# A change to a kernel

A Trainium2 kernel in raw Bass. Each change is traced through the code before it is run; then its result is given, and at the end why.

## The inputs

From the reference program:

~~~python
D_MODEL = 1024
BATCH = 1
SEQ = 1024
DEPTH = 1
DEC_BATCH = 8
DEC_SEQ = 1
PAST_LEN = 2048
PAGE_SIZE = 128
N_HEADS = 8
KV_HEADS = 2
HEADS_PER_GROUP = N_HEADS // KV_HEADS
HEAD_DIM = 64
Q_DIM = N_HEADS * HEAD_DIM
KV_DIM = KV_HEADS * HEAD_DIM
CMP_LEN = 32
CMP_STRIDE = 16
CMP_HID = 2 * HEAD_DIM
SEL_LEN = 64
N_SEL_BLOCKS = 16
WINDOW = 512
Q_BLOCK = 128
GM_GROUPS = 4
GM_CHUNK = 128
GM_DIM = D_MODEL // 2
GM_GROUP_DIM = GM_DIM // GM_GROUPS
D_FF = -(-8 * D_MODEL // (3 * 256)) * 256
PLE_DIM = 256
N_BUCKETS = 32
MAX_DISTANCE = 128
EPS = 1e-6
NEG_INF = -1e30
FORCE_SCORE = 1e6
IN_DIM = Q_DIM + 6 * KV_DIM + 3 * N_HEADS + 2 * GM_DIM + 2 * D_MODEL
kernel_name = 'nsa_gmlp_parallel_hybrid_step'
~~~

The reference program's inputs, by name, type and shape:

~~~text
x_prompt: float32 [1, 1024, 1024]
x_sample: float32 [8, 1, 1024]
cache_cmp_kv: float32 [1, 160, 128, 2, 2, 64]
cache_slc_kv: float32 [1, 160, 128, 2, 2, 64]
state_win_kv: float32 [1, 8, 512, 2, 2, 64]
page_table: int32 [8, 16]
p_prompt: float32 [1, 1, 1024, 256]
p_sample: float32 [1, 8, 1, 256]
rel_bias: float32 [32, 8]
ln_mix_pre: float32 [1, 1024]
w_in: float32 [1, 1024, 4376]
cmp_pe_k: float32 [1, 32, 64]
cmp_w1_k: float32 [1, 2048, 128]
cmp_w2_k: float32 [1, 128, 64]
cmp_pe_v: float32 [1, 32, 64]
cmp_w1_v: float32 [1, 2048, 128]
cmp_w2_v: float32 [1, 128, 64]
gm_ln_g: float32 [1, 512]
gm_ln_b: float32 [1, 512]
gm_ws: float32 [1, 4, 128, 128]
gm_bs: float32 [1, 4, 128]
w_branch_nsa: float32 [1, 512, 1024]
w_branch_gm: float32 [1, 512, 1024]
w_out: float32 [1, 1024, 1024]
ln_mix_post: float32 [1, 1024]
ln_ffn_pre: float32 [1, 1024]
w_ffn_gate: float32 [1, 1024, 2816]
w_ffn_up: float32 [1, 1024, 2816]
w_ffn_down: float32 [1, 2816, 1024]
ln_ffn_post: float32 [1, 1024]
w_ple: float32 [1, 256, 1024]
w_ple_gate: float32 [1, 1024, 1024]
ln_ple_post: float32 [1, 1024]
~~~

## The kernel

This version passes the check below. Parts that the changes do not touch are left out, as marked.

~~~python
import itertools
from contextlib import ExitStack
import concourse.bass as bass
from concourse import mybir
F32 = mybir.dt.float32
F32R = mybir.dt.float32r
I32 = mybir.dt.int32
ALU = mybir.AluOpType
ACT = mybir.ActivationFunctionType
AX = mybir.AxisListType.X
P = 128
D = 1024
T = 1024
B = 8
N = T + B
# ... lines 16 to 35 left out
OH_ALL = OH_SLC + 2048
def tokens(ap):
    return ap.rearrange("p (n w) -> p n w", n=NT)
def chunks(ap, n):
    return ap.rearrange("p (c t) -> p c t", c=n)
class Core:
    pass
class Stage:
    def __init__(self, k, name):
        self.k, self.name, self.stack, self.mine = k, name, ExitStack(), []
    def __enter__(self):
        self.stack.__enter__()
        return self
    def sems(self, names):
        new = [self.k.nc.alloc_semaphore(f"{self.name}_{n}") for n in names.split()]
        self.mine += new
        return new
    def psum(self, what, shape):
        return self.stack.enter_context(self.k.nc.psum_tensor(f"{self.name}_{what}", shape, F32))
    def block(self):
        return self.stack.enter_context(self.k.nc.Block())
    def __exit__(self, *a):
        self.stack.__exit__(*a)
        self.k.used += self.mine
def build(nc, g, out, scratch, kept):
    with ExitStack() as ctx:
        k = Core()
        k.nc, k.g, k.out, k.scratch, k.kept = nc, g, out, scratch, kept
        def sb(name, shape, dt=F32):
            return ctx.enter_context(nc.sbuf_tensor(name, shape, dt))
        base = -(-nc.sbuf_base // 32) * 32
        sizes = {"X": DC * N, "H": DC * N, "Z": 21360, "W": 2048, "CW": 4096, "E": 5632}
        sb("slab", [P, sum(sizes.values()) + 8])
        start, at = {}, base
        for n, words in sizes.items():
            start[n] = at
            at += 4 * words
        def place(name, region, shape, dt=F32, skip=0):
            return nc.alloc_sbuf_tensor_at(name, shape, dt, offset=start[region] + 4 * skip)
        k.X = place("X", "X", [P, DC, N])
        k.HL = place("HL", "X", [P, DC, N], F32R)
        k.Hr = place("Hr", "H", [P, DC * N])
        k.HH = place("HH", "H", [P, DC, N], F32R)
        k.Z = place("Z", "Z", [P, 21360])
        k.AH = place("AH", "Z", [P, FP, N], F32R)
        k.AL = place("AL", "Z", [P, FP, N], F32R, FP * N)
        k.XL = place("XL", "Z", [P, DC, N], F32R)
        k.W = place("W", "W", [P, 2, DC, P])
        k.CW = place("CW", "CW", [P, 4096])
        k.WS = place("WS", "CW", [P, 2, 2, DC, P], F32R)
        k.E = place("E", "E", [P, 5632])
        k.WB = place("WB", "E", [P, 2, 4, P], F32R, 4 * N)
        k.BH = place("BH", "Z", [P, 4, N], F32R, 8 * N)
        k.OGL = place("OGL", "Z", [P, 4, N], F32R, 13104)
        k.ONL = place("ONL", "Z", [P, 4, N], F32R, 17232)
        k.first_in = ctx.enter_context(nc.semaphore("first_in"))
        k.R1 = sb("R1", [P, N])
        k.ident = sb("ident", [P, P])
        k.ones = sb("ones", [P, P])
        k.gains = sb("gains", [P, 5, DC])
# ... lines 96 to 101 stand in the diff
        k.tiny = sb("tiny", [P, 16])
        k.tiny2 = sb("tiny2", [P, 8])
        k.KCS = sb("KCS", [P, 3, HD], F32R)
        k.KH = place("KH", "W", [P, 2, 2, T], F32R)
        k.KL = place("KL", "W", [P, 2, T], F32R, 4096)
        k.QT = place("QT", "H", [P, 2, 2, 2, P], F32R, 7168)
        k.QZ = sb("QZ", [P, 2, 2, 2, P], F32R)
        k.kvtok = k.Z[:, 0:9 * KV].rearrange("p (t f) -> p t f", f=KV)
        o = 9 * KV
        k.Q = chunks(k.Z[:, o:o + 4 * N], 4)
        k.KT3 = chunks(k.Z[:, o + 3 * N:o + 6 * N], 3)
        o += 4 * N
        k.KT = chunks(k.Z[:, o:o + 2 * N], 2)
        o += 2 * N
        k.OG = chunks(k.Z[:, o:o + 4 * N], 4)
        o += 4 * N
        k.ON = chunks(k.Z[:, o:o + 4 * N], 4)
        k.ONr = k.Z[:, o:o + 4 * N]
        k.XA = chunks(k.Z[:, o - 4 * N:o + 4 * N], 8)
        k.MT = chunks(k.Z[:, 0:8 * N], 8)
        k.MX = chunks(k.Z[:, 8 * N:16 * N], 8)
        k.F = chunks(k.Z[:, 2 * FP * N:(2 * FP + 8) * N], 8)
        k.sq = chunks(k.E[:, 2 * N:4 * N], 2)
        k.ssq = k.E[:, 4 * N:5 * N]
        k.wfull = [ctx.enter_context(nc.semaphore(f"weights_full_{i}")) for i in range(2)]
        k.wcount = [0, 0]
        k.vtok = k.E[:, 0:9 * GM].rearrange("p (t f) -> p t f", f=GM)
        k.KC = k.E[:, 0:9 * P].rearrange("p (b n) -> p b n", b=9)
        k.VC = k.E[:, 9 * P:18 * P].rearrange("p (b n) -> p b n", b=9)
        k.cmp_past = [k.ONr[:, 0:4096], k.Hr[:, 0:4096]]
        k.w1 = k.CW[:].rearrange("p (kv c m) -> p kv c m", kv=2, c=16)
        k.cmp_gathered = [ctx.enter_context(nc.semaphore(f"cmp_gathered_{i}")) for i in range(2)]
        k.w1_in = ctx.enter_context(nc.semaphore("w1_in"))
        k.kv_stored = ctx.enter_context(nc.semaphore("kv_stored"))
        xr = k.X[:].rearrange("p c t -> p (c t)")
        k.past = [x[:, 4096 * i:4096 * (i + 1)] for x in (xr, k.Hr) for i in range(2)]
        k.gathered = [ctx.enter_context(nc.semaphore(f"gathered_{i}")) for i in range(4)]
        k.NB = k.E[:, 2304:4352].rearrange("p (h j) -> p h j", h=H)
        k.BC = k.E[:, 4352:5304].rearrange("p (h m) -> p h m", h=H)
        k.WM = sb("WM", [P, P])
        k.att_in = ctx.enter_context(nc.semaphore("att_in"))
        k.rows_stored = ctx.enter_context(nc.semaphore("rows_stored"))
        k.prompt_in = ctx.enter_context(nc.semaphore("prompt_in"))
        k.used = []
        load_x(k)
        project(k)
        compress(k)
        forget_semaphores(k)
        sample_attention(k)
        prompt_attention(k)
        forget_semaphores(k)
        merge(k)
        out_projection(k)
        ffn(k)
        ple(k)
        store_y(k)
def load_x(k):
    nc, g = k.nc, k.g
    with Stage(k, "load") as st:
        xtok = k.Z[:, 0:9 * D].rearrange("p (t f) -> p t f", f=D)
        ps = st.psum("ps", [P, 3, 1024])
        tb = st.psum("tb", [P, 2, 512])
        x_in = st.sems(" ".join(f"x_in_{t}" for t in range(9)))
        gains_turned, gains_out, near_in, repeated, row_done, row_out, pid_done, eye_in, const_in, ones_set, transposed, copied_even, copied_odd, rel_in, rel_sub, pid_in, pid_mul, squared = st.sems(
# ... lines 166 to 275 left out
class SquareSum:
    def __init__(self, k, st):
        self.k = k
        self.go, self.squared, self.summed = st.sems("ssq_go ssq_squared ssq_summed")
# ... lines 280 to 292 left out
def norm_stage(k, name, src, residual=None, onto=None, spill=False, known=False):
    nc = k.nc
    with Stage(k, name) as st:
        ps = st.psum("ps", [P, NT, 512])
        squared, summed, mean, inverse, root, scaled, added_pool, added, spilled = st.sems(
# ... lines 298 to 306 left out
        def _(sp):
            if spill:
                sp.dma_start(k.kept, k.X[:].rearrange("p c t -> p (c t)")).then_inc(spilled, 16)
# ... lines 310 to 364 left out
class NormSplit:
    def __init__(self, k, st, gain, rstd):
        self.k, self.gain, self.rstd = k, gain, rstd
        self.scaled, self.hi_done, self.lo_done = st.sems("h_scaled h_hi h_lo")
# ... lines 369 to 388 left out
class GainSplit:
    def __init__(self, k, st, gain, src):
        self.k, self.gain, self.src = k, gain, src
        self.hi_done, self.lo_done = st.sems("h_hi h_lo")
# ... lines 393 to 412 left out
class RowRoot:
    def __init__(self, k, st, name):
        self.k = k
        self.rs = k.tiny[:, 0:9]
        self.cleared, self.mean, self.inverse, self.rooted = st.sems(" ".join(f"{name}_{x}" for x in ("cleared", "mean", "inverse", "rooted")))
    def clear(self, dve):
        self.k.nc.vector.memset(self.rs[:, TT:TT + 1], 1.0).then_inc(self.cleared, 1)
    def vector(self, dve, ps):
        nc = self.k.nc
        dve.wait_ge(self.cleared, 1)
# ... lines 423 to 451 left out
def project(k):
    nc, g, out, w = k.nc, k.g, k.out, k.g["w_in"]
    NG = 4
    with Stage(k, "proj") as st:
        acc = st.psum("acc", [P, 2, NT, 512])
        tp = st.psum("tp", [P, 2, 512])
        mm_done, acc_free, acted, tr_done, tp_free, hi_done, split_done, split_half, inverse, rooted, spilled, samples_copied = st.sems(
            "mm_done acc_free acted tr_done tp_free hi_done split_done split_half inverse rooted spilled samples_copied")
        gm_in, w_turned, w_masked, stats, norm, v_ready, biased, gated, smp_t, smp, v_stored = st.sems(
            "gm_in w_turned w_masked stats norm v_ready biased gated smp_t smp v_stored")
# ... lines 462 to 496 left out
        def _(sp):
            sp.dma_start(k.kept, k.Z[:, 13104:21360]).then_inc(spilled, 16)
# ... lines 499 to 684 left out
        def _(dve):
# ... lines 686 to 757 left out
            for u in range(at["q", 0], len(users)):
# ... lines 759 to 762 left out
                if users[u] == ("gm", 1):
                    dve.wait_ge(smp_t, 1)
                    for q in range(NG):
                        nc.vector.tensor_scalar(vs[:, q, :], tp[:, 1, q * B:(q + 1) * B], w00[:, q:q + 1], bs[:, q, 0:1],
                                                ALU.mult, ALU.add).then_inc(biased, 1)
                    dve.wait_ge(biased, NG)
# ... lines 769 to 782 left out
        to = k.E[:, 2048 * i:2048 * (i + 1)].rearrange("p (s r d) -> p s r d", s=2, r=16)
# ... lines 784 to 787 left out
def compress(k):
    nc, g = k.nc, k.g
    with Stage(k, "cmp") as st:
# ... lines 791 to 793 left out
        regrouped_k, regrouped_v, w2_in, w2_cleared, pe_copied, tr_done, tp_copied, pre_done, silu_done, kv_done, kv_copied, vc_cleared = st.sems(
# ... lines 795 to 944 left out
def sample_attention(k):
    nc, g = k.nc, k.g
    R = B * H
    with Stage(k, "smp") as st:
# ... lines 949 to 951 left out
        win_in = st.sems(" ".join(f"win_in_{j}" for j in range(4)))
        nb_in, cmp_set, bc_set, edge, keys_hi, keys_lo, keys_lo1, before_in, cleared, placed, qs_placed, q_ready, wide, gate_rows, gp_turned, group_out, scored_cmp, negated, exped_cmp, inverted_cmp, scaled, turned_cmp, turned_out, imp1, imp1_out, imp, imp_out, ranked, spread, mask_out, gates_done, gates_out, new_done, new_out = st.sems(
            "nb_in cmp_set bc_set edge keys_hi keys_lo keys_lo1 before_in cleared placed qs_placed q_ready wide gate_rows gp_turned group_out scored_cmp negated exped_cmp inverted_cmp scaled turned_cmp turned_out "
            "imp1 imp1_out imp imp_out ranked spread mask_out gates_done gates_out new_done new_out")
        win_done, turned, act_copied, dve_copied, self_done, scored, minimum, win_min, exped, selves, totals, pv_done, o_part, o_turned, o_done, zeroed = st.sems(
            "win_done turned act_copied dve_copied self_done scored minimum win_min exped selves totals pv_done o_part o_turned o_done zeroed")
# ... lines 958 to 973 left out
        on = [k.ONr[:, N * i:N * i + 1024] for i in range(4)]
# ... lines 975 to 988 left out
        before = on[1][0:R, 592:856]
# ... lines 990 to 1007 left out
        copied = {"act": act_copied, "dve": dve_copied}
# ... lines 1009 to 1013 left out
        def _(sp):
# ... lines 1015 to 1017 left out
            for b in range(B):
                if b == 4:
                    sp.wait_ge(pv_done, 1)
# ... lines 1021 to 1028 left out
        def _(pool):
            gather_past(k, pool, 3)
            for b in range(4, B):
                pool.wait_ge(pv_done, 1)
# ... lines 1033 to 1038 left out
            pool.wait_ge(pv_done, 2)
# ... lines 1040 to 1051 left out
        def _(pe):
# ... lines 1053 to 1098 left out
            def values(i, x):
# ... lines 1100 to 1108 left out
                if x == 3:
                    last.then_inc(pv_done, 1)
# ... lines 1111 to 1126 left out
            pe.wait_ge(q_ready, 2)
# ... lines 1128 to 1185 left out
        def _(act):
            def copy(dst, src):
                return nc.scalar.activation(dst, src, ACT.Copy)
            def keys_here(i, some):
                for q, j in some:
                    if copier[("keys", i, q, j)][0] == "act":
                        copy_keys(act, copy, act_copied, i, q, j)
            act.wait_ge(cleared, 2)
            for i in range(2):
                own = slice(i * HD, (i + 1) * HD)
                nc.scalar.activation(QM[own, :, 4 * i:4 * i + 4], k.Q[own, :, T:N].rearrange("p c b -> p b c"), ACT.Copy,
                                     scale=-1.0).then_inc(q_ready, 1)
# ... lines 1198 to 1232 left out
        def _(dve):
# ... lines 1234 to 1240 left out
            nc.vector.memset(padded, 0.0).then_inc(cleared, 1)
            nc.vector.memset(GP4, 0.0).then_inc(cleared, 1)
            dve.wait_ge(k.sel_in, 7 * 16)
            dve.wait_ge(cleared, 2)
# ... lines 1245 to 1259 left out
            dve.wait_ge(cleared, 2)
# ... lines 1261 to 1293 left out
            def keys_here(i, some):
                for q, j in some:
                    if copier[("keys", i, q, j)][0] == "dve":
                        copy_keys(dve, nc.vector.tensor_copy, dve_copied, i, q, j)
# ... lines 1298 to 1317 left out
            for i in range(2):
                keys_here(i, units[i][0:8])
                dve.wait_ge(self_done, i + 1)
                if i:
                    dve.wait_ge(selves, 2)
                nc.vector.tensor_copy(selfs, misc[:, 384:386]).then_inc(minimum, 1)
                for q in range(5):
                    if q < 3:
                        keys_here(i, units[i][8 + 4 * q:12 + 4 * q])
                    if q < 4:
                        selected_minimum(i, q)
                dve.wait_ge(scored, 5 * i + 5)
                nc.vector.tensor_reduce(nm[:, 1:2], sc[:, 4, :], AX, ALU.min).then_inc(win_min, 1)
                dve.wait_ge(win_min, 2 * i + 1)
                nc.vector.tensor_tensor(nm[:, 1:2], nm[:, 1:2], selfs[:, 1:2], ALU.min).then_inc(win_min, 1)
                for x in (4, 0, 1, 2, 3):
                    u = ("p", i, x, 0)
                    dve.wait_ge(turned, uses.index(u) + 1)
                    nc.vector.tensor_copy(PT[:, 4 * x:4 * x + 4], tp[:, uses.index(u) % 2, :]
                                          .rearrange("p (c j h) -> p c j h", c=4, j=4)[:, :, :, 0:H]).then_inc(dve_copied, 1)
                dve.wait_ge(exped, 3 * i + 3)
                dve.wait_ge(selves, 2 * i + 2)
                nc.vector.tensor_reduce(total, lay.rearrange("p (r x) -> p r x", r=2), AX, ALU.add).then_inc(totals, 1)
                dve.wait_ge(totals, 3 * i + 1)
                nc.vector.reciprocal(F, total).then_inc(totals, 1)
                dve.wait_ge(totals, 3 * i + 2)
                nc.vector.tensor_tensor(F, F, gates[:, i, 1:3], ALU.mult).then_inc(totals, 1)
                dve.wait_ge(totals, 3 * i + 3)
                if i:
                    dve.wait_ge(keys_hi, 3)
                    nc.vector.tensor_tensor(k.KL[g1_], k.KT[g1_, :, 0:T], k.KH[g1_, 1].bitcast(F32), ALU.subtract).then_inc(keys_lo1, 1)
                dve.wait_ge(new_out, 1)
                dve.wait_ge(pv_done, i + 1)
                a, b_ = VR[:, i, 0, :], VR[:, i, 1, :]
                nc.vector.scalar_tensor_tensor(out=a, in0=a, scalar=lay[:, 2:3], in1=misc[:, 0:P], op0=ALU.mult, op1=ALU.add).then_inc(o_part, 1)
                nc.vector.scalar_tensor_tensor(out=b_, in0=b_, scalar=lay[:, 5:6], in1=misc[:, P:2 * P], op0=ALU.mult, op1=ALU.add).then_inc(o_part, 1)
                nc.vector.tensor_scalar(OH, misc[:, 2 * P:3 * P], gates[:, i, 0:1], None, ALU.mult).then_inc(o_part, 1)
                dve.wait_ge(o_part, 5 * i + 3)
                nc.vector.scalar_tensor_tensor(out=OH, in0=a, scalar=F[:, 0:1], in1=OH, op0=ALU.mult, op1=ALU.add).then_inc(o_part, 1)
                dve.wait_ge(o_part, 5 * i + 4)
                nc.vector.scalar_tensor_tensor(out=OH, in0=b_, scalar=F[:, 1:2], in1=OH, op0=ALU.mult, op1=ALU.add).then_inc(o_part, 1)
                dve.wait_ge(o_turned, i + 1)
                for gr in range(2):
                    h0 = slice(gr * HD, (gr + 1) * HD)
                    nc.vector.tensor_copy(k.ON[h0, :, T + 4 * i:T + 4 * i + 4],
                                          misc[h0, 0:P].rearrange("p (j x) -> p x j", j=4)[:, 4 * gr:4 * gr + 4, :]).then_inc(o_done, 1)
                if i == 0:
                    attention_constants()
            dve.wait_ge(keys_lo1, 1)
            dve.wait_ge(cmp_set, 7)
            dve.wait_ge(edge, 2)
            dve.wait_ge(o_done, 4)
            dve.wait_ge(gates_out, 2)
            dve.wait_ge(group_out, 1)
def prompt_attention(k):
    nc = k.nc
    S = 8 * TT
    with Stage(k, "att") as st:
        sS = st.psum("slc", [P, 1024])
# ... lines 1377 to 1384 stand in the diff
        QT = k.QT
        small = k.tiny
        nm = [small[:, 0:3], small[:, 3:6]]
        l = [small[:, 6:9], small[:, 9:12], small[:, 12:15]]
        li = [k.tiny2[:, 0:3], k.tiny2[:, 3:6]]
        lo = [k.tiny2[:, 6:7], k.tiny2[:, 7:8]]
        plan, ng, g0, copier = [], [], [], []
        counts = {"act": 0, "dve": 0}
        for small in range(TT // 2):
            for c, t, gr in itertools.product(range(4), (small, TT - 1 - small), range(2)):
                    wb = list(range(max(0, t - 4), t + 1))
                    plan.append((t, c, gr, wb))
                    g0.append(len(copier))
                    ng.append(-(-(t + 1 + len(wb) + 1) // 4))
                    for q in range(ng[-1]):
                        who = "dve" if q == ng[-1] - 1 else "act"
                        counts[who] += 1
                        copier.append((who, counts[who]))
        copied = {"act": act_copied, "dve": dve_copied}
        S0 = [512 * gr if t < 4 else 0 for t, c, gr, wb in plan]
        W0 = [512 * gr if t < 3 else 0 for t, c, gr, wb in plan]
        CMP = [W0[s] + (448 if plan[s][0] < 3 else 640) for s in range(S)]
        def blocks(s):
            t, c, gr, wb = plan[s]
            return [P * j for j in range(t + 1)] + [1024 + P * j for j in range(len(wb))] + [1664]
        def turned(s, j):
            if s % 4 < 3:
                return flat[s % 4][:, j * P:(j + 1) * P]
            return k.kvtok[:, j % 8, (j // 8) * P:(j // 8 + 1) * P]
        def turned_group(s, q, m):
            if s % 4 < 3:
                return flat[s % 4][:, 512 * q:512 * q + m * P].rearrange("p (j n) -> p j n", n=P)
            return k.kvtok[:, 4 * (q % 2):4 * (q % 2) + m, P * (q // 2):P * (q // 2 + 1)]
        def evacuate(s, q):
            m = min(4, len(blocks(s)) - 4 * q)
            bank = (g0[s] + q) % 3
            return turned_group(s, q, m), tp[:, bank, 0:m * P].rearrange("p (j n) -> p j n", n=P)
# ... lines 1422 to 1436 stand in the diff
                _, c, gr, _ = plan[s]
                return k.QT[:, (s // 4) % 2, (s // 2) % 2, gr, :], k.QZ[:, (s // 4) % 2, (s // 2) % 2, gr, :]
            def selected_scores(s):
                t, c, gr, wb = plan[s]
                q, q_own = queries(s)
                if s % 4 == 0:
                    pe.wait_ge(q_ready, 4 * (s // 4) + 4)
                free = s - 1 if S0[s] else s
                if free > 0:
                    pe.wait_ge(exp_s, free)
                w = (t + 1) * P
                for a in range(0, w, 512):
                    e = min(w, a + 512)
                    o = sS[:, S0[s] + a:S0[s] + e]
                    nc.tensor.matmul(o, q, k.KH[:, gr, 0, a:e], start=True, stop=False)
                    last = nc.tensor.matmul(o, q_own, k.KL[:, 0, a:e], start=False, stop=True)
                last.then_inc(scored_s, 1)
            def window_scores(s):
                t, c, gr, wb = plan[s]
                q, q_own = queries(s)
                free = s - 1 if W0[s] else s
                if free > 0:
                    pe.wait_ge(exp_w, free)
                w, k0 = len(wb) * P, wb[0] * P
                for a in range(0, w, 512):
                    e = min(w, a + 512)
                    o = sW[:, W0[s] + a:W0[s] + e]
                    nc.tensor.matmul(o, q, k.KH[:, gr, 1, k0 + a:k0 + e], start=True, stop=False)
                    nc.tensor.matmul(o, q_own, k.KL[:, 1, k0 + a:k0 + e], start=False, stop=True)
                o = sW[:, CMP[s]:CMP[s] + HD]
                nc.tensor.matmul(o, q, k.KCS[:, gr, :], start=True, stop=False)
                nc.tensor.matmul(o, q_own, k.KCS[:, 2, :], start=False, stop=True).then_inc(scored_w, 1)
            def turns(s):
                t, c, gr, wb = plan[s]
                cols = blocks(s)
                for q in range(ng[s]):
                    g = g0[s] + q
                    need = 1 + (4 * q + 3 > t) + (4 * q + 3 > t + len(wb))
                    pe.wait_ge(p_ready, 3 * s + need)
                    if g >= 3:
                        who, n = copier[g - 3]
                        pe.wait_ge(copied[who], n)
                    for j, a in enumerate(cols[4 * q:4 * q + 4]):
                        last = nc.tensor.transpose(tp[:, g % 3, j * P:(j + 1) * P], PR[s % 3][:, a:a + P], k.ident[:])
                    last.then_inc(pt_done, 1)
            def products(p, half):
                t, c, _, wb = plan[2 * p]
                keys = [(b, 384) for b in range(t + 1)] + [(b, 640) for b in wb]
                n = len(keys) + 1
                span = range(0, n // 2) if half == 0 else range(n // 2, n)
                for q in range(span[0] // 4, span[-1] // 4 + 1):
                    who, m = copier[g0[2 * p + 1] + q]
                    pe.wait_ge(copied[who], m)
                if half == 0 and p:
                    pe.wait_ge(o_copied, p)
                for j, gr in [(j, gr) for j in span for gr in range(2)]:
                    o = op[gr * HD:(gr + 1) * HD, 0:P]
                    if j < n - 1:
                        b, f = keys[j]
                        last = nc.tensor.matmul(o, k.kvtok[:, b, f + gr * HD:f + (gr + 1) * HD], turned(2 * p + gr, j),
                                                start=(j == 0), stop=False)
                    else:
                        last = nc.tensor.matmul(o, k.VC[:, 8, gr * HD:(gr + 1) * HD], turned(2 * p + gr, j),
                                                start=False, stop=True)
                if half == 1:
                    last.then_inc(pv_done, 1)
            pe.wait_ge(cleared, 4)
            for s in range(S + 4):
                if s < S:
                    selected_scores(s)
                if 2 <= s < S + 2:
# ... lines 1508 to 1515 stand in the diff
                t, c, gr, wb = plan[s]
                if s >= 3:
                    act.wait_ge(pt_done, g0[s - 2])
                pr, b, w = PR[s % 3], s % 2, (t + 1) * P
                act.wait_ge(neg_s, s + 1)
                nc.scalar.activation(pr[:, 0:w], sS[:, S0[s]:S0[s] + w], ACT.Exp, bias=nm[b][:, 0:1], scale=-1.0,
                                     accum_out=l[s % 3][:, 0:1]).then_inc(exp_s, 1)
            def window_exps(s):
                t, c, gr, wb = plan[s]
                pr, b, w = PR[s % 3], s % 2, len(wb) * P
                act.wait_ge(neg_w, 2 * s + 2)
                nc.scalar.activation(pr[:, 1024:1024 + w], sW[:, W0[s]:W0[s] + w], ACT.Exp, bias=nm[b][:, 1:2], scale=-1.0,
                                     accum_out=l[s % 3][:, 1:2])
                nc.scalar.activation(pr[:, 1664:1664 + NCP], sW[:, CMP[s]:CMP[s] + NCP], ACT.Exp, bias=nm[b][:, 2:3], scale=-1.0,
                                     accum_out=l[s % 3][:, 2:3]).then_inc(exp_w, 1)
            def copies(s):
                for q in range(ng[s]):
                    if copier[g0[s] + q][0] == "act":
                        act.wait_ge(pt_done, g0[s] + q + 1)
                        if s >= 4:
                            act.wait_ge(pv_done, s // 2 - 1)
                        dst, src = evacuate(s, q)
                        nc.scalar.activation(dst, src, ACT.Copy).then_inc(act_copied, 1)
            def output(p):
                t, c, _, _ = plan[2 * p]
                act.wait_ge(pv_done, p + 1)
                nc.scalar.activation(k.ON[:, c, t * P:(t + 1) * P], op[:, 0:P], ACT.Copy).then_inc(o_copied, 1)
            act.wait_ge(cleared, 3)
            for s in range(S + 5):
                if s % 2 == 0 and s >= 6:
                    output((s - 6) // 2)
                if 2 <= s < S + 2:
                    copies(s - 2)
                if s < S:
                    selected_exps(s)
                    window_exps(s)
        @block.gpsimd
        def _(pool):
            for s in range(S):
                t, c, gr, wb = plan[s]
                h = c + 4 * gr
                for j, (a, w, ready) in enumerate(((0, (t + 1) * P, factor_s), (1024, len(wb) * P, factor_w), (1664, NCP, factor_w))):
                    r = (j + 1) % 3
                    x = PR[s % 3][:, a:a + w]
                    pool.wait_ge(ready, s + 1)
                    nc.gpsimd.tensor_scalar(x, x, li[s % 2][:, j:j + 1], k.gtok[:, t, 3 * h + r:3 * h + r + 1], ALU.mult, ALU.mult).then_inc(p_ready, 1)
        @block.vector
        def _(dve):
            def queries(i):
                t, c = plan[4 * i][0:2]
                q = k.Q[:, c, 0:T].rearrange("p (t n) -> p t n", n=P)[:, t:TT - t:TT - 1 - 2 * t, :]
                if i >= 2:
                    dve.wait_ge(scored_w, 4 * (i - 1))
                for gr in range(2):
                    own = slice(gr * HD, (gr + 1) * HD)
                    nc.vector.tensor_scalar(QT[own, i % 2, :, gr, :], q[own], -1.0, None, ALU.mult).then_inc(q_hi, 1)
                for gr in range(2):
                    own, other = slice(gr * HD, (gr + 1) * HD), slice((1 - gr) * HD, (2 - gr) * HD)
                    dve.wait_ge(q_hi, 2 * i + gr + 1)
                    nc.vector.scalar_tensor_tensor(out=QT[other, i % 2, :, gr, :], in0=q[own], scalar=-1.0,
                                                   in1=QT[own, i % 2, :, gr, :].bitcast(F32), op0=ALU.mult,
                                                   op1=ALU.subtract).then_inc(q_ready, 1)
                    nc.vector.tensor_copy(k.QZ[own, i % 2, :, gr, :], QT[own, i % 2, :, gr, :].bitcast(F32)).then_inc(q_ready, 1)
            done = [0]
            def selected_minima(s):
# ... lines 1581 to 1584 left out
                dve.wait_ge(scored_s, s + 1)
                w, top = (t + 1) * P, 3.0e38
                if w > near:
                    nc.vector.tensor_reduce(nm[b][:, 0:1], sS[:, S0[s]:S0[s] + w - near], AX, ALU.min).then_inc(biased, 1)
                    done[0] += 1
                    dve.wait_ge(biased, done[0])
                    top = nm[b][:, 0:1]
                x = sS[:, S0[s] + w - near:S0[s] + w]
                nc.vector.tensor_tensor_reduce(out=x, in0=x, in1=nb, scale=1.0, scalar=top, op0=ALU.add, op1=ALU.min,
                                               accum_out=nm[b][:, 0:1]).then_inc(neg_s, 1)
            def window_minima(s):
# ... lines 1596 to 1600 left out
                dve.wait_ge(scored_w, s + 1)
                w, top, far = len(wb) * P, 3.0e38, 0
                if len(wb) == 5:
                    x, far = sW[:, 0:P], P
                    nc.vector.tensor_tensor_reduce(out=x, in0=x, in1=k.WM[:], scale=1.0, scalar=top, op0=ALU.add, op1=ALU.min,
                                                   accum_out=nm[b][:, 1:2]).then_inc(biased, 1)
                    done[0] += 1
                if w - near > far:
                    nc.vector.tensor_reduce(lo[b], sW[:, w0 + far:w0 + w - near], AX, ALU.min).then_inc(biased, 1)
# ... lines 1610 to 1612 left out
                nc.vector.tensor_tensor_reduce(out=x, in0=x, in1=k.BC[:, h, a:a + NCP], scale=1.0, scalar=3.0e38, op0=ALU.add,
                                               op1=ALU.min, accum_out=nm[b][:, 2:3]).then_inc(neg_w, 1)
                if w - near > far:
                    dve.wait_ge(biased, done[0])
                    top = lo[b]
                    if far:
                        nc.vector.tensor_tensor(lo[b], lo[b], nm[b][:, 1:2], ALU.min).then_inc(biased, 1)
                        done[0] += 1
                        dve.wait_ge(biased, done[0])
                x = sW[:, w0 + w - near:w0 + w]
                nc.vector.tensor_tensor_reduce(out=x, in0=x, in1=nb, scale=1.0, scalar=top, op0=ALU.add, op1=ALU.min,
                                               accum_out=nm[b][:, 1:2]).then_inc(neg_w, 1)
            def selected_inverse(s):
                dve.wait_ge(exp_s, s + 1)
                if s >= 2:
                    dve.wait_ge(p_ready, 3 * s - 5)
                nc.vector.reciprocal(li[s % 2][:, 0:1], l[s % 3][:, 0:1]).then_inc(factor_s, 1)
            def window_inverses(s):
                dve.wait_ge(exp_w, s + 1)
                if s >= 2:
                    dve.wait_ge(p_ready, 3 * s - 3)
                nc.vector.reciprocal(li[s % 2][:, 1:3], l[s % 3][:, 1:3]).then_inc(factor_w, 1)
            def copies(s):
                for q in range(ng[s]):
                    if copier[g0[s] + q][0] == "dve":
                        dve.wait_ge(pt_done, g0[s] + q + 1)
                        if s >= 4:
                            dve.wait_ge(pv_done, s // 2 - 1)
                        dst, src = evacuate(s, q)
                        nc.vector.tensor_copy(dst, src).then_inc(dve_copied, 1)
            for b in range(3):
                nc.vector.memset(PR[b][:, 1664:1792], 0.0).then_inc(cleared, 1)
            nc.vector.memset(k.QZ[:].bitcast(F32), 0.0).then_inc(cleared, 1)
            dve.wait_ge(cleared, 4)
# ... lines 1647 to 1660 left out
def merge(k):
    nc, g, w = k.nc, k.g, k.g["w_in"]
    with Stage(k, "merge") as st:
        acc = st.psum("acc", [P, 2, NT, 512])
        gates_done, branch_done, scaled, sig, gated, merged, hi_done, split_half, split_done, bw_hi, bw_done, b_hi, b_lo = st.sems(
# ... lines 1666 to 1687 left out
                    sp.wait_ge(bw_done, u)
                if j == 0:
                    for gr in range(2):
                        sp.dma_start(k.W[gr * HD:(gr + 1) * HD, 1, 0:4, :], nsa[gr][:, :, m * P:(m + 1) * P]).then_inc(k.wfull[1], 16)
                else:
                    sp.dma_start(k.W[:, 1, 0:4, :], weight(g["w_branch_gm"], m * P)).then_inc(k.wfull[1], 16)
            sp.wait_ge(split_done, 16)
            sp.dma_start(k.W[:, 0, 0:8, :], weight(g["w_out"], 0)).then_inc(k.wfull[0], 16)
        @block.tensor
        def _(pe):
            for u, (j, m) in enumerate(tiles):
                if u == 0:
                    pe.wait_ge(split_half, 1)
                    split_tile(k, acc, 0, 0, k.HH, k.HL, 4, more=True, wait=(pe, h.lo_done))
                    pe.wait_ge(split_done, 1)
                    split_tile(k, acc, 0, 0, k.HH, k.HL, DC, first=4, wait=(pe, h.lo_done)).then_inc(gates_done, 1)
                else:
                    pe.wait_ge(split_done, u + 1)
                    pe.wait_ge(scaled, u)
                    split_tile(k, acc, 0, u % 2, k.HH, k.HL, DC).then_inc(gates_done, 1)
                pe.wait_ge(bw_done, u + 1)
                if u:
                    pe.wait_ge(gated, u)
                for c in range(4):
                    if m == 0:
                        pe.wait_ge(b_lo, 4 * (1 - j) + c + 1)
                    for part, src in ((0, k.BH), (0, low[j]), (1, k.BH)):
                        for n in range(NT):
                            last = nc.tensor.matmul(acc[:, 1, n, 0:NW], k.WB[:, part, c, :], src[:, c, n * NW:(n + 1) * NW],
                                                    start=(c == 0 and part == 0 and src is k.BH), stop=(c == 3 and part == 1))
                last.then_inc(branch_done, 1)
        @block.gpsimd
        def _(pool):
            pool.wait_ge(k.first_in, 32)
            for b in range(2):
                c = slice(4 * b, 4 * b + 4)
                nc.gpsimd.tensor_copy(k.WS[:, 0, 0, c, :], first_gate[:, c, :]).then_inc(hi_done, 1)
                pool.wait_ge(hi_done, b + 1)
                nc.gpsimd.tensor_tensor(k.WS[:, 0, 1, c, :], first_gate[:, c, :], k.WS[:, 0, 0, c, :].bitcast(F32),
                                        ALU.subtract).then_inc(split_half if b == 0 else split_done, 1)
            branch = [0]
            for u, (j, m) in enumerate(tiles):
                if u:
                    pool.wait_ge(k.wfull[0], base[0] + 16 * u)
                    if u >= 2:
                        pool.wait_ge(gates_done, u - 1)
                    split_weights(k, pool, 0, u % 2, DC, hi_done, u + 1, split_done)
                    branch[0] += 32 if j == 0 else 16
                    pool.wait_ge(k.wfull[1], base[1] + branch[0])
                    pool.wait_ge(branch_done, u)
                wb = k.W[:, 1, 0:4, :] if u else first_branch
                nc.gpsimd.tensor_copy(k.WB[:, 0], wb).then_inc(bw_hi, 1)
                pool.wait_ge(bw_hi, u + 1)
                nc.gpsimd.tensor_tensor(k.WB[:, 1], wb, k.WB[:, 0].bitcast(F32), ALU.subtract).then_inc(bw_done, 1)
            pool.wait_ge(k.wfull[0], base[0] + 16 * 16)
            pool.wait_ge(gates_done, 15)
            split_weights(k, pool, 0, 0, DC, hi_done, 17, split_done)
        @block.scalar
        def _(act):
            def high(j):
# ... lines 1748 to 1753 stand in the diff
                if u == 8:
                    act.wait_ge(branch_done, 8)
                    high(0)
                act.wait_ge(scaled, u + 1)
                nc.scalar.activation(SA[:, u % 2, :], SA[:, u % 2, :], ACT.Sigmoid).then_inc(sig, 1)
        @block.vector
        def _(dve):
            def lows(j):
                for c in range(4):
# ... lines 1763 to 1768 stand in the diff
                dve.wait_ge(gates_done, u + 1)
                if u >= 2:
                    dve.wait_ge(gated, u - 1)
                nc.vector.tensor_tensor(tokens(SA[:, u % 2, :]), acc[:, 0, :, 0:NW], tokens(k.R1[:]), ALU.mult).then_inc(scaled, 1)
                if u == 8:
                    lows(0)
                dve.wait_ge(sig, u + 1)
                dve.wait_ge(branch_done, u + 1)
                if j == 1:
                    nc.vector.tensor_tensor(tokens(k.MT[:, m, :]), tokens(SA[:, u % 2, :]), acc[:, 1, :, 0:NW], ALU.mult).then_inc(gated, 1)
                else:
                    if m >= 2:
                        dve.wait_ge(merged, m - 1)
                    nc.vector.tensor_tensor(tokens(TM[:, u % 2, :]), tokens(SA[:, u % 2, :]), acc[:, 1, :, 0:NW], ALU.mult).then_inc(gated, 1)
                    dve.wait_ge(gated, u + 1)
                    nc.vector.tensor_tensor(k.MT[:, m, :], k.MT[:, m, :], TM[:, u % 2, :], ALU.add).then_inc(merged, 1)
            dve.wait_ge(merged, 8)
def one(ap, m):
    return tokens(ap[:, bass.ds(m, 1), :].rearrange("p a t -> p (a t)"))
def out_projection(k):
    nc, g = k.nc, k.g
    with Stage(k, "out") as st:
        acc = st.psum("acc", [P, 2, NT, 512])
        mm_done, acc_free, hi_done, split_done, m_hi, m_lo, x_back = st.sems(
            "mm_done acc_free hi_done split_done m_hi m_lo x_back")
        squares = SquareSum(k, st)
        base = list(k.wcount)
        k.wcount[0] += 3 * 16
        k.wcount[1] += 4 * 16
        block = st.block()
        @block.sync
        def _(sp):
            for m in range(1, 8):
                if m >= 3:
                    sp.wait_ge(split_done, m - 2)
                sp.dma_start(k.W[:, m % 2, :, :], weight(g["w_out"], m * P)).then_inc(k.wfull[m % 2], 16)
            sp.wait_ge(m_lo, DC)
            sp.dma_start(k.Z[:, 0:DC * N], k.kept).then_inc(x_back, 16)
            sp.wait_ge(x_back, 16)
        @block.gpsimd
        def _(pool):
            for m in range(1, 8):
                pool.wait_ge(k.wfull[m % 2], base[m % 2] + 16 * ((m + 1) // 2 if m % 2 else m // 2))
                if m >= 2:
                    pool.wait_ge(mm_done, m - 1)
                split_weights(k, pool, m % 2, m % 2, DC, hi_done, m - 1, split_done)
        @block.tensor
        def _(pe):
            for m in range(8):
                if m:
                    pe.wait_ge(split_done, m)
                if m >= 2:
                    pe.wait_ge(acc_free, m - 1)
                split_tile(k, acc, m % 2, m % 2, k.HH, k.HL, DC, wait=(pe, m_lo) if m == 0 else None).then_inc(mm_done, 1)
        @block.scalar
        def _(act):
            for c in range(DC):
                nc.scalar.activation(k.HH[:, c, :], k.MT[:, c, :], ACT.Copy).then_inc(m_hi, 1)
            for m in range(8):
                act.wait_ge(mm_done, m + 1)
# ... lines 1829 to 1840 left out
def ffn(k):
    nc, g = k.nc, k.g
    with Stage(k, "ffn") as st:
        acc = st.psum("acc", [P, 2, NT, 512])
        aux = st.psum("aux", [P, 2, 512])
        gate_done, up_done, silu_done, gated, down_done, acc_free, hi_done, split_done, slot_ok, a_hi, a_lo, x_back, scaled, rescaled, spread, mixed, x_new, squared2, summed2, r_copied, spilled, zeroed = st.sems(
            "gate_done up_done silu_done gated down_done acc_free hi_done split_done slot_ok a_hi a_lo x_back scaled rescaled spread mixed x_new squared2 summed2 r_copied spilled zeroed")
# ... lines 1848 to 1865 left out
        def _(sp):
# ... lines 1867 to 1877 left out
            sp.dma_start(k.X[:].rearrange("p c t -> p (c t)"), k.kept).then_inc(x_back, 16)
            sp.wait_ge(x_back, 16)
# ... lines 1880 to 1956 left out
        def _(act):
# ... lines 1958 to 1966 left out
            act.dma_start(k.kept, k.Z[:, 0:DC * N]).then_inc(spilled, 16)
# ... lines 1968 to 2036 left out
def ple(k):
    nc, g = k.nc, k.g
    with Stage(k, "ple") as st:
        acc = st.psum("acc", [P, 2, NT, 512])
        tp = st.psum("tp", [P, 2, 512])
        p_in, tr_done, tr_copied, gate_done, e_done, sig, gated, hi_done, split_done, slot_ok, spread, mixed, x_new, x_hi, x_lo, scaled = st.sems(
# ... lines 2043 to 2141 left out
def store_y(k):
    nc = k.nc
    with Stage(k, "store") as st:
        ps = st.psum("ps", [P, 2, 2, 1024])
        turned, scaled, summed, stores = st.sems("turned scaled summed stores")
# ... lines 2147 to 2246 left out
def kernel(**inputs):
# ... lines 2248 to 2261 left out
    kept = nc.dram_tensor("kept_x", (128, 8 * 1032), _mybir.dt.float32, kind="Internal").ap()
    build(nc, g, out, scratch, kept)
    r = _run(nc, [arrays], core_ids=[0])
    return tuple(_np.asarray(r.results[0][f"out_{n}"]).reshape(full) for n, _, full in _OUTS)
~~~

## The check

Each version is built for the chip and then run in the instruction-level simulator with its race detector on. The run must end, and the outputs must be finite and agree with the reference within bounds. A version can fail by a data race, a semaphore race, a deadlock, NaN or inf, wrong values, a read of memory that it has not written, or a refusal by the build. The simulator fills memory that was never written with NaN and refuses most reads of bytes that still belong to an earlier tile.

## Change 1, to the kernel above

~~~diff
--- before.py
+++ after.py
@@ -96,6 +96,7 @@
         k.gtok = sb("gtok", [P, TT, 24])
         k.gfm = sb("gfm", [24, B])
         k.sel = sb("sel", [P, 496])
+        k.x_back = ctx.enter_context(nc.semaphore("x_back"))
         k.sel_in = ctx.enter_context(nc.semaphore("sel_in"))
         k.pid = sb("pid", [P, B], I32)
         k.relb = sb("relb", [33, H])
@@ -1377,8 +1378,8 @@
         sW = st.psum("win", [P, 1024])
         tp = st.psum("tp", [P, 3, 512])
         op = st.psum("op", [P, 512])
-        q_hi, q_ready, scored_s, scored_w, biased, neg_s, neg_w, exp_s, exp_w, factor_s, factor_w, p_ready, pt_done, act_copied, dve_copied, pv_done, o_copied, cleared, x_back = st.sems(
-            "q_hi q_ready scored_s scored_w biased neg_s neg_w exp_s exp_w factor_s factor_w p_ready pt_done act_copied dve_copied pv_done o_copied cleared x_back")
+        q_hi, q_ready, scored_s, scored_w, biased, neg_s, neg_w, exp_s, exp_w, factor_s, factor_w, p_ready, pt_done, act_copied, dve_copied, pv_done, o_copied, cleared = st.sems(
+            "q_hi q_ready scored_s scored_w biased neg_s neg_w exp_s exp_w factor_s factor_w p_ready pt_done act_copied dve_copied pv_done o_copied cleared")
         xr = k.X[:].rearrange("p c t -> p (c t)")
         PR = [k.Hr[:, 0:1792], k.Hr[:, 1792:3584], xr[:, 5920:7712]]
         flat = [xr[:, 4128:5920], k.Hr[:, 3584:5376], k.Hr[:, 5376:7168]]
@@ -1422,15 +1423,15 @@
         block = st.block()
         @block.sync
         def _(sp):
-            sp.dma_start(xr[:, 0:4 * N], k.kept[:, 0:4 * N]).then_inc(x_back, 16)
+            sp.dma_start(xr[:, 0:4 * N], k.kept[:, 0:4 * N]).then_inc(k.x_back, 16)
             sp.dma_start(k.kvtok[:, 0:8, 256:384], weight(k.g["w_in"], GB0)).then_inc(k.first_in, 16)
             sp.dma_start(k.kvtok[:, 0:4, 512:640], weight(k.g["w_branch_gm"], 0)).then_inc(k.first_in, 16)
             sp.wait_ge(k.first_in, 32)
             sp.wait_ge(pv_done, S // 2 - 1)
-            sp.dma_start(xr[:, 4 * N:5 * N], k.kept[:, 4 * N:5 * N]).then_inc(x_back, 16)
+            sp.dma_start(xr[:, 4 * N:5 * N], k.kept[:, 4 * N:5 * N]).then_inc(k.x_back, 16)
             sp.wait_ge(pt_done, g0[S - 1])
-            sp.dma_start(xr[:, 5 * N:8 * N], k.kept[:, 5 * N:8 * N]).then_inc(x_back, 16)
-            sp.wait_ge(x_back, 48)
+            sp.dma_start(xr[:, 5 * N:8 * N], k.kept[:, 5 * N:8 * N]).then_inc(k.x_back, 16)
+            sp.wait_ge(k.x_back, 16)
         @block.tensor
         def _(pe):
             def queries(s):
@@ -1508,8 +1509,9 @@
                     turns(s - 2)
                 if s < S:
                     window_scores(s)
-                if s >= 4:
-                    products(s // 2 - 2, s % 2)
+                if s >= 4 and s % 2 == 0:
+                    products(s // 2 - 2, 0)
+                    products(s // 2 - 2, 1)
         @block.scalar
         def _(act):
             def selected_exps(s):
@@ -1748,6 +1750,8 @@
                 for c in range(4):
                     nc.scalar.activation(k.BH[:, c, :], raw[j][:, c, :], ACT.Copy).then_inc(b_hi, 1)
             for c in range(DC):
+                if c >= 4:
+                    act.wait_ge(k.x_back, 32 if c == 4 else 48)
                 h.scalar(act, c)
             high(1)
             for u, (j, m) in enumerate(tiles):
@@ -1763,6 +1767,8 @@
                     dve.wait_ge(b_hi, 4 * (1 - j) + c + 1)
                     nc.vector.tensor_tensor(low[j][:, c, :], raw[j][:, c, :], k.BH[:, c, :].bitcast(F32), ALU.subtract).then_inc(b_lo, 1)
             for c in range(DC):
+                if c >= 4:
+                    dve.wait_ge(k.x_back, 32 if c == 4 else 48)
                 h.vector(dve, c)
             lows(1)
             for u, (j, m) in enumerate(tiles):
~~~

### Trace

1. The diff in order.
 - Hunk 1 adds `k.x_back`, a semaphore held by the whole build.
 - Hunk 2 removes the stage's `x_back` from the name list and string in `prompt_attention`.
 - Hunk 3 points the three restoring DMAs at `k.x_back`. They write X words 0 to 4N, 4N to 5N and 5N to 8N. The last SP wait drops from 48 to 16.
 - Hunk 4 runs both halves of `products` on even `s`, touching `op`, `turned` buffers and `pv_done`.
 - Hunks 5 and 6 make the scalar and vector queues of `merge` wait for 32 at c = 4 and for 48 at c = 5, 6, 7, ahead of `h.scalar` and `h.vector`.

2. Names and lifetime. The two sides of the unpacking each lose one name, so 18 names meet 18 targets. `Stage.__exit__` does `self.k.used += self.mine`, and `k.x_back` is in no stage's `mine`. The `forget_semaphores` after `prompt_attention` follows `used` as far as the printed lines show, so the count should survive into `merge`. `k.first_in` lives the same way. The `x_back` semaphores in `out_projection` and `ffn` are separate stage objects.

3. Does the new `products` order deadlock? S = 8·TT = 64. At PE iteration s = 4, p = 0: `turns(2)` has been issued in this iteration and `turns(1)` in iteration 3, so half 1 waits only for copies of s = 0 and 1. The scalar queue does `copies(1)` in its iteration 3, before anything there that needs `pv_done` of pair 0: `output(0)` comes at iteration 6. The vector engine takes one copy per s; its loop lines are left out, but the copy itself asks `pt_done` and, for s >= 4, `pv_done` at s // 2 - 1.
 Middle trip, s = 34, p = 15: half 0 waits `o_copied` 15, which `output(14)` gives at scalar iteration 34. That output waits `pv_done` 15, given by pair 14 at PE iteration 32. Last trip: s = 66 gives p = 31; s = 67 does nothing. All 32 pairs increment `pv_done` once, so no wait loses its increment.

4. Does the earlier half 1 read a `turned` buffer too early? For both parities half 0 covers `range(0, n // 2)` and half 1 the rest. Each half waits on the copiers of groups `span[0] // 4` to `span[-1] // 4` of s = 2p + 1. Each copier counter belongs to a queue that copies s in order, and the scalar and vector queues are strict FIFO by the Trainium skill's TensorE page. The last group of each s belongs to the vector engine and the others to scalar. Half 1's last group is the vector's, whose count also covers s = 2p; the scalar groups of s = 2p + 1 waited for cover all scalar groups of 2p when at least one is waited for in half 0. That guard is the same set of groups as before, only sooner. A `pv_done` that arrives earlier still follows both halves' matmuls, which complete in program order. The accumulation group in `op` remains j = 0 starting and j = n - 1 stopping.

5. Do the restoring DMAs overwrite live data? N = 1032. DMA 2 writes 4128 to 5160, inside `flat[0]` = 4128:5920, used by s % 4 = 0. The last such s is 60, pair 30, and `pv_done` 31 covers pairs 0 to 30. DMA 3 writes 5160 to 8256, including `PR[2]` = 5920:7712. The last s with s % 3 = 2 is 62, and `pt_done` at g0[63] covers every transpose of it. Both writes start after the last reader.

6. Which chunk does each wait in `merge` protect? Chunk c is X words c·N to (c + 1)·N. DMA 1 restores c = 0 to 3, DMA 2 restores c = 4, DMA 3 restores c = 5 to 7. So 16, 32 and 48 are meant as "DMA 1", "DMAs 1 and 2", "all". The 48 can be met only by all three in full, and both queues that call `h` wait it before c = 5. Chunks 0 to 3 rest on the SP wait for 16 before the block ends.

7. Can a count of 16 mean anything other than DMA 1? SP issues DMA 1 and goes on: `sp.wait_ge(k.first_in, 32)` counts two other DMAs, `sp.wait_ge(pv_done, S // 2 - 1)` counts TensorE, `sp.wait_ge(pt_done, g0[S - 1])` likewise. None of the three waits on `x_back` and no attention engine reads words 0 to 4N. So by the semaphore graph DMA 2 may be outstanding when DMA 3 is issued on the same semaphore. The Trainium skill's DMA page states that completion is not FIFO per issuing engine, and warns that with two DMAs in flight on one semaphore a partial threshold can pass before the earlier one has landed.

8. The same question for 32. DMA 3 is issued after `pt_done`, with no wait on DMA 2. Hence 32 can be DMA 1 plus DMA 3, or a mixture of engine increments, while c = 4 is still being written. `h.scalar(act, 4)` and `h.vector(dve, 4)` would then touch X chunk 4, and `HL` aliases the same region. The former final wait for 48 took the whole total, where the order of the increments did not matter; both partial thresholds are new.

9. Is the same shape closed elsewhere? In `out_projection` a slot's next weight DMA is issued after `split_done`, which follows the wait on the previous one, so partial counts are ordered there. For these loads `load_x` and the sample stage use one semaphore per slot: `x_in_{t}`, `win_in_{j}`, `gathered_{i}`. No such ordering line exists between the last two `k.x_back` DMAs.

10. Weighing. The `products` order and the buffer overwrites close on their waits. The faults are the partial waits for 32 on a semaphore with two unordered DMAs in flight. In practice DMA 1 lands long before the others, so values would probably be right, and a data race on X would be the consequence of the same ambiguity. The first thing met is SP's wait for 16. The forecast is a semaphore race.

Verdict before the run: it fails with a semaphore race (chance of passing: 14 in 100).

### Result

The version failed with a semaphore race.

~~~text
SemaphoreRace: Activation (I-11511) waits for semaphore $101 x_back >= 32, which can be met by SP (I-4601) (incremented it to 32) and also by SP (I-4603) (incremented it to 48): on hardware the wait may pass after either.
~~~

## Trying a fix

Step 8 found the reported wait: `x_back >= 32` in `merge`, which I-4601 (to 32) or I-4603 (to 48) can meet. The vector queue repeats the 32. SP must order all three restoring DMAs; that settles every threshold at its source.

~~~diff
--- before.py
+++ after.py
@@ -1429,8 +1429,9 @@
             sp.wait_ge(k.first_in, 32)
             sp.wait_ge(pv_done, S // 2 - 1)
+            sp.wait_ge(k.x_back, 16)
             sp.dma_start(xr[:, 4 * N:5 * N], k.kept[:, 4 * N:5 * N]).then_inc(k.x_back, 16)
             sp.wait_ge(pt_done, g0[S - 1])
+            sp.wait_ge(k.x_back, 32)
             sp.dma_start(xr[:, 5 * N:8 * N], k.kept[:, 5 * N:8 * N]).then_inc(k.x_back, 16)
-            sp.wait_ge(k.x_back, 16)
         @block.tensor
         def _(pe):
~~~

SP now counts 16 before it issues DMA 2 and 32 before DMA 3, so each later increment is ordered after those that a lower threshold counts. DMA 3 may still land during `merge`, where both queues wait for 48. No semaphore is added and no wait depends on a later DMA. The remaining risk is a left-out line of `NormSplit` or `merge` that touches chunks 5 to 7 before that wait. A pass is likely. Chance of passing: 83 in 100.

The patched version passed the check.

The run confirms that the reported semaphore race is gone and that no other failure met the check; on a chip it was not run. The patch cures it with more order than needed: DMA 3 now waits for DMA 2, and DMA 2 can no longer land during `merge`, so the waits for 32 there protect nothing further. Only DMA 3 keeps that overlap. A semaphore for each DMA would settle the thresholds with no order between the DMAs, so the try's "SP must order all three restoring DMAs" is too strict. The forecast's risk rested on left-out lines of `NormSplit` and `merge`; the line that makes `h` is left out too, so whether `h` is a `NormSplit` is not shown.

## Why change 1 failed

Among DMAs on one semaphore, an increment that a wait did not count is safe only if it is ordered after the wait or after the increments that the wait counted; here it was after neither. The Trainium skill's DMA page supports this: completion is not FIFO per issuing engine. The older kernel was protected by its only wait, for the full 48. A chip could read a stale chunk 4 (not run).

The trace in hindsight. Steps 7 and 8 decided it. Step 10 is false in "The first thing met is SP's wait for 16": the message names Activation's wait for 32. Why the wait for 16 was not named is not shown; the patched version puts it ahead of DMA 2, so it counts DMA 1 alone. Step 8 did not note that `turns(62)` stands before pair 30's products in the trip s = 64, so `pt_done` has reached `g0[S - 1]` when `pv_done` reaches 31: the last two DMAs went out with nothing left to wait for between them. Step 3 leaned on the left-out vector loop and step 8 on the left-out body of `h`. The patched version keeps the `products` order and the places of the DMA writes, and its pass bears out the conclusions of steps 3 and 5 for the simulator. What `h` reads of chunk 4 stays unprinted.

To carry over. When one closing wait for several DMAs is split into staged thresholds, check that every increment a threshold does not count is ordered after the wait or after the increments that the threshold counts; otherwise the count does not say which transfer has landed.
